# A change to a kernel

A Trainium2 kernel in raw Bass. Each change is traced through the code before it is run; then its result is given, and at the end why.

## The inputs

From the reference program:

~~~python
D_MODEL = 1024
BATCH = 1
SEQ = 256
DEPTH = 4
N_MIXERS = 3
N_LAYERS_A = (DEPTH + 2) // 3
N_LAYERS_B = (DEPTH + 1) // 3
N_LAYERS_C = DEPTH // 3
A_HEADS = 8
A_DK = 128
A_DV = 128
A_QK_W = A_HEADS * A_DK
A_V_W = A_HEADS * A_DV
A_CONV = 4
A_CHUNK = 64
A_IN_W = 2 * A_QK_W + 2 * A_V_W + 2 * A_HEADS
B_DH = 64
B_HEADS = D_MODEL // (2 * B_DH)
B_BLOCK = 128
REL_BUCKETS = 32
REL_MAX_DIST = 128
C_CHUNK = 128
C_HALF = 2 * D_MODEL
C_GROUPS = 8
C_GW = C_HALF // C_GROUPS
N_EXPERTS = 16
N_GROUPS = 4
EXPERTS_PER_GROUP = N_EXPERTS // N_GROUPS
TOP_K = 2
D_EXPERT = 512
DN_ALPHA = (2 * DEPTH) ** 0.25
DN_BETA = (8 * DEPTH) ** -0.25
EPS = 1e-5
kernel_name = "hybrid_deltanet_diffattn_gmlp_groupmoe"
_drawn_inputs = setup_inputs
def setup_inputs(seed: int = 0) -> dict:
    key = jax.random.key(seed)
    ks = iter(jax.random.split(key, 40))
    f32 = jnp.float32
    def nrm(shape, scale):
        return jax.random.normal(next(ks), shape, f32) * scale
    def gain(shape):
        return 1.0 + nrm(shape, 0.02)
    nA, nB, nC = N_LAYERS_A, N_LAYERS_B, N_LAYERS_C
    a_decay = jax.random.uniform(next(ks), (nA, A_HEADS), f32, 1.0, 16.0)
    dt = jnp.exp(jax.random.uniform(next(ks), (nA, A_HEADS), f32, math.log(1e-3), math.log(1e-1)))
    return {
        "x": nrm((BATCH, SEQ, D_MODEL), 1.0),
        "ln_mix_g": gain((DEPTH, D_MODEL)),
        "ln_mix_b": nrm((DEPTH, D_MODEL), 0.02),
        "ln_ffn_g": gain((DEPTH, D_MODEL)),
        "ln_ffn_b": nrm((DEPTH, D_MODEL), 0.02),
        "a_w_in": nrm((nA, D_MODEL, A_IN_W), D_MODEL ** -0.5),
        "a_conv": nrm((nA, A_CONV, 2 * A_QK_W + A_V_W), A_CONV ** -0.5),
        "a_a_log": jnp.log(a_decay),
        "a_dt_bias": dt + jnp.log(-jnp.expm1(-dt)),
        "a_norm_g": gain((nA, A_DV)),
        "a_w_out": nrm((nA, A_V_W, D_MODEL), A_V_W ** -0.5 * DN_BETA),
        "b_w_in": nrm((nB, D_MODEL, 3 * D_MODEL), D_MODEL ** -0.5),
        "b_lambda": nrm((nB, 4, B_DH), 0.1),
        "b_norm_g": gain((nB, 2 * B_DH)),
        "b_w_out": nrm((nB, D_MODEL, D_MODEL), D_MODEL ** -0.5 * DN_BETA),
        "rel_bias": nrm((REL_BUCKETS, B_HEADS), 0.2),
        "c_w_in": nrm((nC, D_MODEL, 2 * C_HALF), D_MODEL ** -0.5),
        "c_ln_g": gain((nC, C_HALF)),
        "c_ln_b": nrm((nC, C_HALF), 0.02),
        "c_w_s": nrm((nC, C_GROUPS, C_CHUNK, C_CHUNK), C_CHUNK ** -0.5),
        "c_b_s": gain((nC, C_GROUPS, C_CHUNK)),
        "c_w_out": nrm((nC, C_HALF, D_MODEL), C_HALF ** -0.5 * DN_BETA),
        "w_router": nrm((D_MODEL, N_EXPERTS), D_MODEL ** -0.5),
        "router_bias": nrm((N_EXPERTS,), 0.01),
        "e_w1": nrm((DEPTH, N_EXPERTS, D_MODEL, D_EXPERT), D_MODEL ** -0.5),
        "e_w3": nrm((DEPTH, N_EXPERTS, D_MODEL, D_EXPERT), D_MODEL ** -0.5),
        "e_w2": nrm((DEPTH, N_EXPERTS, D_EXPERT, D_MODEL), D_EXPERT ** -0.5 * DN_BETA),
    }
def setup_inputs(seed=0):
    import zlib
    import numpy as np
    out = dict(_drawn_inputs(seed))
    spreads = {}
    factors = {'a_norm_g': 2.977, 'b_norm_g': 3.091, 'c_ln_g': 21.365, 'c_ln_b': 46.419, 'c_b_s': 14.085}
    for name, (base, spread) in spreads.items():
        noise = np.random.default_rng([zlib.crc32(name.encode()), seed]).standard_normal(out[name].shape)
        drawn = base * np.exp(spread * noise) if base else spread * noise
        out[name] = __import__('jax').numpy.asarray(drawn.astype(out[name].dtype))
    for name, factor in factors.items():
        out[name] = (out[name] * factor).astype(out[name].dtype)
    return out
~~~

## The kernel

This version passes the check below. Parts that the changes do not touch are left out, as marked.

~~~python
import math
from contextlib import ExitStack
import concourse.bass as bass
from concourse import mybir
F32 = mybir.dt.float32
ACT = mybir.ActivationFunctionType
ALU = mybir.AluOpType
AX = mybir.AxisListType.X
P = 128
D = 1024
SEQ = 256
TT = SEQ // P
KC = D // P
# ... lines 14 to 16 left out
E = 16
# ... lines 18 to 24 left out
BIG = 1e30
LEVELS = 6
CAP = 64
PASS_STEPS = 10
GATHER_STEPS = 3
# ... lines 30 to 35 stand in the diff
C_ID, C_NEG, C_LV, C_IDC, C_CUM, C_BLK, C_TRI, C_CD = 0, 128, 192, 576, 640, 768, 896, 1024
C_IOTA = C_CD + 2 * E
C_FOLD = C_IOTA + 2 * CAP
C_SLOT = C_FOLD + E
Q = 32
# ... lines 41 to 47 left out
class Turns:
    def __init__(self):
        self.count = [0] * 8
        self.at = {}
    def take(self, bank, *key):
        self.at[key] = (bank, self.count[bank])
        self.count[bank] += 1
    def loop(self, key, per_pass, passes):
        self.at[key] = list(self.count)
        self.count = [c + n * passes for c, n in zip(self.count, per_pass)]
def plan(kinds, with_moe, w):
    turns, units = Turns(), []
# ... lines 60 to 62 left out
        for tt in range(TT):
            for g in range(2):
                turns.take(2 + g, "oT", i, tt, g)
        for nh in range(2):
# ... lines 67 to 69 left out
    for k in range(KC):
        turns.take(k, "ht", 0, k)
    turns.take(0, "cols")
    turns.take(1, "relrow")
    for i, kind in enumerate(kinds):
# ... lines 75 to 137 left out
        else:
# ... lines 139 to 150 left out
                turns.take(g % 4, "uT", i, g)
            for nh in range(2):
                for tt in range(TT):
                    turns.take(4 + 2 * tt + nh, "y", i, tt, nh)
# ... lines 155 to 165 stand in the diff
            for k in range(KC):
                turns.take(CG_BANKS[k], "cg", i, k)
            turns.loop(("moe", i), PAIR_TURNS, E // 2)
            units.append(("moe", i))
        if i < len(kinds) - 1:
            for k in range(KC):
                turns.take(k, "ht", 2 * i + 2, k)
    return turns.at, units
# ... lines 174 to 176 left out
def place_units(units):
# ... lines 178 to 180 left out
    def put(key, src, slot, after):
        times[slot] += 2 if src is None and (key[2] < 4 or slot == HALVES) else 1
# ... lines 183 to 185 left out
    for src, last in units:
# ... lines 187 to 197 left out
        for slot, after in soon:
            put((i,) + waiting.pop(0), None, slot, after)
        put((i,) + second, None, COMPACT, ends[ALL_KINDS[i]])
        for slot, after in free[len(soon):] + [(LATE, None)]:
            put((i,) + waiting.pop(0), None, slot, after)
        free = []
        for p in range(E // 2):
            for step, part in enumerate(((0, 1), (2, 3), None, (4,), (5,))):
                if part is None:
# ... lines 207 to 217 left out
def trunk(nc, w, out, kinds=ALL_KINDS, with_moe=True):
    at, units = plan(kinds, with_moe, w)
    loads, where = place_units(units)
    n_layers = len(kinds)
    with ExitStack() as ctx:
        def sb(name, shape):
            return ctx.enter_context(nc.sbuf_tensor(name, shape, F32))
        def sem(name):
            return ctx.enter_context(nc.semaphore(name))
# ... lines 227 to 229 left out
        HT = sb("HT", [P, KC, SEQ])
        gB = sb("gB", [P, D])
        bB = sb("bB", [P, D])
        K_ = sb("consts_sb", [P, C_SB])
        ident = K_[:, C_ID:C_ID + P]
# ... lines 235 to 240 left out
        fold = K_[:, C_FOLD:C_FOLD + E]
# ... lines 242 to 251 left out
        lncols = sb("lncols", [P, P])
# ... lines 253 to 265 left out
        wr = sb("wr", [P, KC, 2 * E])
# ... lines 267 to 278 left out
        before = sb("before", [P, 2, 8 + E])
# ... lines 280 to 292 left out
        EGB, S = view(15360, HEADS, P), view(16384, HEADS, P)
# ... lines 294 to 330 left out
        logitT = work[:, 6144:6144 + SEQ]
# ... lines 332 to 334 left out
        XH = view(0, TT, D)
        rt = view(8192, 8, TT * E)
# ... lines 337 to 351 left out
        bank = [ctx.enter_context(nc.psum_tensor(f"bank{b}", [P, 512], F32)) for b in range(8)]
# ... lines 353 to 364 left out
        toep_in = sem("toep_in")
        cpar_in = sem("cpar_in")
        consts_set = sem("consts_set")
        var_ready = sem("var_ready")
# ... lines 369 to 374 stand in the diff
        spots_ready = sem("spots_ready")
        rows_out = sem("rows_out")
        rows_back = sem("rows_back")
        selb_step = sem("selb_step")
# ... lines 379 to 432 left out
        def wait_data(eng, *key):
            b, n = at[key]
            eng.wait_ge(filled[b], n + 1)
            return bank[b]
        def wait_copy(eng, *key):
            b, n = at[key]
            eng.wait_ge(drained[b], n + 1)
        def reads(j, tt, c, hg):
# ... lines 441 to 446 stand in the diff
        block = ctx.enter_context(nc.Block())
        @block.sync
        def _(sp):
            def load(s, src):
                sp.dma_start(ring[s][:, :, :], src).then_inc(slot_in[s], 16)
            def load_expert(s, i, p, q, skip=()):
                if q < 4:
                    e, m = p * 2 + q // 2, 4 * (q % 2)
                    flat_slot = [x[:, c * 2048:(c + 1) * 2048] for x in pieces[s] for c in range(2 // len(pieces[s]))]
                    parts = [(flat_slot[n], w[name][i, e].rearrange("(p m) n -> p m n", p=P)[:, m:m + 4, :]) for n, name in enumerate(("e_w1", "e_w3"))]
                else:
                    src = w["e_w2"][i, p * 2 + q % 2].rearrange("(p m) n -> p m n", p=P)
                    share = 4 // len(pieces[s])
                    parts = [(piece, src[:, c * share:(c + 1) * share, :]) for c, piece in enumerate(pieces[s])]
                for c, (piece, src) in enumerate(parts):
# ... lines 462 to 465 left out
            def release(last):
                if last[0] == "moe":
                    _, i, p, step = last
                    if p and step == 1:
                        sp.wait_ge(filled[4], at[("moe", i)][4] + p)
                    elif (p, step) == (E // 2 - 1, STEPS):
                        sp.wait_ge(filled[4], at[("moe", i)][4] + E // 2)
                    else:
                        sp.wait_ge(weights_read, p * STEPS + ((STEPS * (E // 2) - 1) * i + step))
                elif last[0] == "gathered":
                    b, n = at[("cg", last[1], KC - 1)]
                    sp.wait_ge(filled[b], n + 1)
                    sp.wait_ge(h_ready, 4 * last[1] + 4)
                else:
                    b, n = at[last]
# ... lines 481 to 485 left out
            for key, src, slot, after in loads:
                if key == 1:
                    sp.wait_ge(rows_for_cols, N_ROWS)
                if after is not None:
                    release(after)
                if after is not None and after[0] == "moe" and after[1] == brought:
# ... lines 492 to 495 left out
                if after is None and slot == LATE:
                    b, n = at["y", key[0], TT - 1, 1]
# ... lines 498 to 521 left out
        last_phase = phases[-1][0]
# ... lines 523 to 525 left out
        def _(pool):
# ... lines 527 to 529 left out
            pool.memset(wr[:, :, E:], 0.0).then_inc(consts_set, 1)
            pool.memset(epsc[:, 0:1], EPS).then_inc(consts_set, 1)
            pool.memset(epsc[:, 1:2], L2EPS).then_inc(consts_set, 1)
            for k in range(KC):
                wait_data(pool, "ht", 0, k)
# ... lines 535 to 537 left out
            def residual(phase, which, i):
# ... lines 539 to 545 left out
                if which and with_moe:
                    pool.wait_ge(spots_ready, i + 1)
                    for n in range(2):
                        for tt in range(TT):
                            pool.indirect_dma_start(choice_rows, bass.IndirectOffsetOnAxis(ap=spots[:, n * TT + tt:n * TT + tt + 1], axis=0),
                                                    XH[:, tt, :], None).then_inc(rows_out, 16)
# ... lines 552 to 554 left out
                if not which:
                    for k in range(KC):
                        wait_data(pool, "ht", phase, k)
                else:
                    pool.wait_ge(xhat_ready, 6 * i + 4)
# ... lines 560 to 618 left out
            for i, kind in enumerate(kinds):
# ... lines 620 to 626 left out
        def _(act):
            own = Chain(act, a_chain)
            a = nc.scalar.activation
            act.dma_start(ident, w["consts"][:, C_ID:C_ID + P]).then_inc(ident_in, 16)
            rows = [(convrows[:, j, :], w["a_conv"][j].rearrange("t (c p) -> (t c) p", p=P)) for j in range(2)]
            for n, name in enumerate(("ln_mix_g", "ln_mix_b")):
                rows.append((mixrows[DEPTH * n:DEPTH * n + DEPTH, :], w[name]))
            for n, name in enumerate(("ln_ffn_g", "ln_ffn_b")):
# ... lines 635 to 648 left out
            small.append((wr[:, :, 0:E], w["w_router"].rearrange("(p k) n -> p k n", p=P)))
# ... lines 650 to 655 left out
            def ht_chunks(phase):
                for k in range(0, KC, 2):
                    ps = wait_data(act, "ht", phase, k)
                    c = (0 if phase % 2 else 2) * 32 + (phase - 1) // 2 * 8 + k
                    emptied(a(HT[:, k, :], ps[:, 0:SEQ], ACT.Identity, scale=lncols[:, c:c + 1],
                              bias=lncols[:, c + 32:c + 33]), "ht", phase, k)
            ln_count = 0
# ... lines 663 to 672 stand in the diff
                    a(rs[:, 0, ts], mv[:, ts, 1], ACT.Sqrt, bias=epsc[:, 0:1]).then_inc(rstd_ready, 1)
            def heads_root(nn, tt):
                ahead(ACT.Sqrt)
                act.wait_ge(ss_ready, 2 * nn + tt + 1)
                a(ssq[:, 2, tt, :], ssq[:, 0, tt, :], ACT.Sqrt, bias=epsc[:, 0:1], scale=1.0 / P).then_inc(rms_ready, 1)
            def heads_out_T(i, tt, dst):
                ps = wait_data(act, "oT", i, tt, 0)
                emptied(a(dst(tt)[:, 0:4, :], wide(ps[:, :]), ACT.Copy), "oT", i, tt, 0)
            def delta(i, j, nn):
                def rates():
                    emptied(a(abr[:, 0:2, :, :].rearrange("p k t h -> p t k h"),
                              wait_data(act, "ab", i)[:, 0:32].rearrange("p (t k h) -> p t k h", t=TT, k=2), ACT.Copy), "ab", i)
                    act.wait_ge(ab_mid, 2 * j + 1)
                    own.link(a(abr[:, 4, :, :], abr[:, 3, :, :], ACT.Exp, scale=-1.0))
                    own.then(a(abr[:, 5, :, :], abr[:, 1, :, :], ACT.Exp, scale=-1.0))
                    own.then(a(abr[:, 4, :, :], abr[:, 4, :, :], ACT.Ln, bias=1.0))
                    a(gsc[:, 7, 0, :], alog[:, j, :], ACT.Exp).then_inc(ab_exp, 1)
                def rel_rows():
                    emptied(a(relrow[:, :], wait_data(act, "relrow")[0:HEADS, 0:TOEP], ACT.Copy), "relrow")
# ... lines 692 to 697 left out
                def tap(c):
# ... lines 699 to 705 left out
                    a(dst, ps[:, 0:SEQ], ACT.Copy, scale=convcols[:, j, 72 + c:73 + c]).then_inc(tap_ready, 1)
                for c in range(17):
# ... lines 708 to 712 left out
                    if c == 9:
                        emptied(a(rateT, wait_data(act, "abq", i)[:, 0:SEQ], ACT.Copy), "abq", i)
                    if c == 13:
                        rates()
                for c in range(16, 24):
# ... lines 718 to 722 left out
                    emptied(a(lnr[n % 2], ps[:, :], ACT.Ln, bias=epsc[:, 1:2]), "ss", i, n)
                    wait_copy(act, "ss", i, n)
                    a(lnr[n % 2], lnr[n % 2], ACT.Exp, scale=-0.5).then_inc(rnorm, 1)
# ... lines 726 to 734 left out
                a(gsc[:, 5, :, :], gsc[:, 3, :, :], ACT.Exp).then_inc(gexp, 1)
                for tt in range(TT):
                    for hg in range(2):
# ... lines 738 to 740 left out
                        a(half(EGB, hg), wide(ps[:, :]), ACT.Exp).then_inc(egb_ready, 1)
# ... lines 742 to 804 left out
            def attention(i, j):
                if j == 0:
                    act.wait_ge(lam_dot, 1)
                    a(lm[:, 2:4], lm[:, 0:2], ACT.Exp).then_inc(lam_exp, 1)
                for c in range(16):
                    ps = wait_data(act, "qkT", i, c)
                    emptied(a((bq, bk)[c // 8][:, c % 8, :], ps[:, 0:SEQ], ACT.Copy, scale=0.125 if c < 8 else 1.0), "qkT", i, c)
                def v_in(tt, nh):
                    emptied(a(Vb[:, tt, nh * 512:(nh + 1) * 512], wait_data(act, "v", i, tt, nh)[:, :], ACT.Copy), "v", i, tt, nh)
                for h in range(HEADS + 2):
                    if h < HEADS:
                        act.wait_ge(nmax, HEADS * j + h + 1)
                        for m in range(2):
                            a(L[h % 2][:, m, 0:P], L[h % 2][:, m, 0:P], ACT.Exp, bias=sm[:, h, m:m + 1], accum_out=sm[:, h, 4 + m:5 + m])
                            ins = a(L[h % 2][:, m, P:TOEP], L[h % 2][:, m, P:TOEP], ACT.Exp, bias=sm[:, h, 2 + m:3 + m], accum_out=sm[:, h, 6 + m:7 + m])
# ... lines 820 to 822 left out
                    if 1 <= h <= HEADS:
# ... lines 824 to 826 left out
                        emptied(a(PT[(h - 1) % 2], ps[:, 0:TOEP], ACT.Copy), "pT", i, h - 1)
                    if h >= 2:
                        g = h - 2
                        emptied(a(bO[:, g, :], wait_data(act, "ob", i, g)[:, 0:SEQ], ACT.Copy), "ob", i, g)
            def gmlp(i, j):
                for k in range(KC):
                    wait_data(act, "ht", 2 * i, k)
# ... lines 834 to 836 left out
                for u in (4, 5, 6, 7, 0, 1, 2, 3):
# ... lines 838 to 841 left out
                    if u == 7:
                        ln_rstd()
                for g in range(0, 8, 2):
                    ps = wait_data(act, "uT", i, g)
                    emptied(a(uT[:, 2 * g:2 * g + 2, :], ps[:, :].rearrange("p (a b) -> p a b", a=2), ACT.Copy), "uT", i, g)
# ... lines 847 to 856 left out
                act.dma_start(bB[:, :], bcast(w[b][i], D)).then_inc(rows_in, 16)
            def toeplitz():
                act.wait_ge(rel_out, 16)
                act.dma_start(flip, w["consts"][:, C_FLIP:C_ALL]).then_inc(toep_in, 16)
                for lo, n, off in ((0, P, P), (P, SEQ, 0)):
# ... lines 862 to 869 stand in the diff
                def pair(it, lead):
                    more = GATHER_STEPS if lead else 0
                    counted = [act.value_load(counts[0:1, bass.ds(it * 2 + j, 1)], min_val=0, max_val=SEQ) for j in range(2)]
                    def turned(j):
                        b = 2 + j
                        act.wait_ge(filled[b], it * 3 + (first[b] + 2))
                        a(hT[j], bank[b][:, SEQ:].rearrange("p (m c) -> p m c", m=4), ACT.Copy).then_inc(drained[b], 1)
                    for j in range(2):
# ... lines 878 to 881 left out
                        a(sil[j][CAP:, :], bank[b][0:CAP, :], ACT.Silu).then_inc(silu_h, 1)
                        with act.If(counted[j] > CAP):
                            with act.Fori(1, PASSES) as n:
                                with act.If(counted[j] > n * Q + Q):
                                    b0 = act.snap(steps_done)
                                    act.wait_ge(baton, b0 + (more + 2))
                                    a(m_sil[CAP:, 0:SEQ], bank[5][0:CAP, 0:SEQ], ACT.Silu).then_inc(baton, 1)
                                    act.wait_ge(baton, b0 + (more + 5))
                                    a(m_turned[:, 0:SEQ + P], bank[6][:, 0:SEQ + P], ACT.Copy).then_inc(baton, 1)
                                    act.wait_ge(baton, b0 + (more + 7))
                                    a(m_y, bank[7][:, :], ACT.Copy).then_inc(baton, 1)
                                    act.reg_add(steps_done, steps_done, PASS_STEPS + more)
                    for j in range(2):
                        if lead or j:
                            turned(j)
                        if lead and j:
                            for k in range(1, KC, 2):
# ... lines 899 to 902 left out
                                emptied(a(xc[:, k, 0:2 * SEQ], ps[:, :], ACT.Identity, scale=lncols[:, c:c + 1], bias=lncols[:, c + 32:c + 33]), "cg", i, k)
                    for j in range(2):
                        b = 2 + j
                        act.wait_ge(filled[b], it * 3 + (first[b] + 3))
                        for nh in range(2):
                            ins = a(y_[CAP * j:CAP * (j + 1), nh * 512:(nh + 1) * 512], bank[b][nh * CAP:(nh + 1) * CAP, :], ACT.Copy)
# ... lines 909 to 916 left out
            for i, kind in enumerate(kinds):
# ... lines 918 to 922 left out
                    attention(i, j)
                    for tt in range(TT):
                        heads_root(nn, tt)
                        heads_out_T(i, tt, lambda n: bOT[:, :, n * P:(n + 1) * P])
                    nn += 1
# ... lines 928 to 936 stand in the diff
                    ln_rstd(TT)
                if 1 in kinds[i + 1:i + 2]:
                    toeplitz()
                if i < n_layers - 1:
                    ht_chunks(2 * i + 2)
        @block.vector
        def _(dve):
            v = nc.vector
            own = Chain(dve, v_chain)
            def ht_chunks(phase):
                for k in range(0 if phase == 0 else 1, KC, 1 if phase == 0 else 2):
                    ps = wait_data(dve, "ht", phase, k)
                    if phase == 0:
                        emptied(v.tensor_copy(HT[:, k, :], ps[:, 0:SEQ]), "ht", phase, k)
                    else:
                        c = (0 if phase % 2 else 2) * 32 + (phase - 1) // 2 * 8 + k
                        emptied(v.tensor_scalar(HT[:, k, :], ps[:, 0:SEQ], lncols[:, c:c + 1], lncols[:, c + 32:c + 33],
                                                ALU.mult, ALU.add), "ht", phase, k)
# ... lines 955 to 966 left out
            def root(ts):
                dve.wait_ge(rstd_ready, rsq)
                c = slice(ts[0], ts[-1] + 1)
# ... lines 970 to 976 left out
            def normalise(phase, tt):
                for kh in range(2):
                    dst = src = H[:, tt, kh * 512:(kh + 1) * 512]
                    ready = xhat_ready
                    if phase % 2:
                        dst = XH[:, tt, kh * 512:(kh + 1) * 512].rearrange("t (k p) -> t k p", p=P)
                        src = H[:, tt, :].rearrange("t (p k) -> t k p", k=KC)[:, 4 * kh:4 * kh + 4, :]
                    elif tt:
                        src, ready = bank[6 + kh][:, :], drained[6 + kh]
                    v.tensor_scalar(dst, src, mv[:, tt, 0:1], rs[:, 3, tt:tt + 1], ALU.subtract, ALU.mult).then_inc(ready, 1)
            def layer_norm(phase):
                i = phase // 2 - 1
                first = at[("moe", i)]
                def bank_stats(tt, nh):
                    b = 4 + 2 * tt + nh
                    dve.wait_ge(filled[b], first[b] + E // 2)
                    if tt == 0:
                        dve.wait_ge(drained[b], first[b] + E // 2 - 1)
                        sl = H[:, 0, nh * 512:(nh + 1) * 512]
                        v.tensor_tensor(sl, bank[b][:, :], sl, ALU.add).then_inc(drained[b], 1)
                        dve.wait_ge(drained[b], first[b] + E // 2)
                        block_stats(H, 0, nh)
                    else:
                        own.then(v.bn_stats(stats[:, tt, 6 * nh:6 * nh + 6], bank[b][:, :]))
# ... lines 1001 to 1007 left out
                if phase == last_phase:
                    dve.wait_ge(rows_in, 32 * len(phases))
                    for tt in range(TT):
                        if tt:
                            root((tt,))
                        for nh in range(2):
                            c = slice(nh * 512, (nh + 1) * 512)
                            src = bank[6 + nh][:, :] if tt else H[:, tt, c]
# ... lines 1016 to 1022 left out
            def add_mixed(i, out_T):
                for tt in range(TT):
                    for nh in range(2):
# ... lines 1026 to 1028 left out
                        wait_copy(dve, "y", i, tt, nh)
                        block_stats(H, tt, nh)
                        if out_T is not None and (tt, nh) == (0, 0):
                            heads_out_T(i, 1, out_T)
                        if nh:
# ... lines 1034 to 1039 stand in the diff
            def heads_sums(X2, tt):
                own.wait()
                v.tensor_reduce(ssq[:, 0, tt, :], X2, AX, ALU.add).then_inc(ss_ready, 1)
            def heads_gain(O_, gain, tt):
                own.then(v.tensor_tensor(O_(tt), O_(tt), gain(tt), ALU.mult))
            def heads_scale(nn, O_, scale, tt):
                dve.wait_ge(rms_ready, 2 * nn + tt + 1)
                own.link(v.reciprocal(ssq[:, 1, tt, :], ssq[:, 2, tt, :]))
                own.link(v.tensor_scalar(ssq[:, 3, tt, :], ssq[:, 1, tt, :], scale, None, ALU.mult))
# ... lines 1049 to 1052 left out
            def delta(i, j, nn):
# ... lines 1054 to 1125 left out
                def inverse(tt):
# ... lines 1127 to 1147 left out
                    for hg in range(2):
                        wait_copy(dve, "R", i, tt, LEVELS - 1, hg)
                        v.tensor_tensor(half(X, hg), half(X, hg), beta(6, tt, slice(4 * hg, 4 * hg + 4)), ALU.mult).then_inc(scaled_rows, 1)
                    for hg in range(2):
                        ps = wait_data(dve, "XF", i, tt, hg)
                        v.tensor_tensor(half(Tig, hg), chunked(ps[:, 0:256]), beta(4, tt, slice(4 * hg, 4 * hg + 4)), ALU.mult).then_inc(tig_ready, 1)
# ... lines 1154 to 1248 left out
            def route(i):
                wait_copy(dve, "rt", i)
# ... lines 1251 to 1284 left out
            def experts(i, nres):
# ... lines 1286 to 1297 left out
                def pair_x(g):
                    sl = x_[:, 4 * g:4 * g + 4, :]
                    v.tensor_tensor(sl, bank[g][:, :].rearrange("p (k c) -> p k c", k=4),
                                    lncols[:, g_col + 4 * g:g_col + 4 * g + 4].unsqueeze(2).to_broadcast([P, 4, 2 * CAP]), ALU.mult).then_inc(x_scaled, 1)
# ... lines 1302 to 1347 left out
                def scattered(s):
                    for b in range(4, 8):
                        dve.wait_ge(drained[b], s + first[b])
                        dve.wait_ge(filled[b], s + (first[b] + 1))
                        v.tensor_tensor(part(b), bank[b][:, :], part(b), ALU.add).then_inc(drained[b], 1)
                def pair(it, lead):
# ... lines 1354 to 1383 left out
                    for j in range(2):
# ... lines 1385 to 1391 left out
                        v.tensor_tensor(by_m(h_[j]), bank[b][CAP:, :], sil[j][CAP:, :], ALU.mult).then_inc(drained[b], 1)
# ... lines 1393 to 1398 left out
                        with dve.If(counted[j] > CAP):
                            with dve.Fori(1, PASSES) as n:
                                with dve.If(counted[j] > n * Q + Q):
# ... lines 1402 to 1404 left out
                                    if lead:
                                        dve.wait_ge(baton, b0 + 2)
                                        v.tensor_tensor(m_x, bank[4][:, 0:SEQ].rearrange("p (k c) -> p k c", k=KC), columns(g_col, Q), ALU.mult).then_inc(baton, 1)
# ... lines 1408 to 1410 left out
                                    v.tensor_tensor(by_m(m_h[:, 0:SEQ]), bank[5][CAP:, 0:SEQ], m_sil[CAP:, 0:SEQ], ALU.mult).then_inc(baton, 1)
# ... lines 1412 to 1417 left out
                    if lead:
                        for k in range(0, KC, 2):
# ... lines 1420 to 1422 left out
                            emptied(v.tensor_scalar(xc[:, k, 0:2 * SEQ], ps[:, :], lncols[:, g_col + k:g_col + k + 1],
                                                    lncols[:, b_col + k:b_col + k + 1], ALU.mult, ALU.add), "cg", i, k)
# ... lines 1425 to 1441 left out
            ht_chunks(0)
            ps = wait_data(dve, "cols")
            v.tensor_copy(lncols[:, 64:], ps[:, 64:P])
            v.tensor_copy(lncols[:, 0:64].rearrange("p (r k) -> p k r", k=KC), ps[:, 400:464].rearrange("p (k r) -> p k r", k=KC))
# ... lines 1446 to 1451 left out
            for i, kind in enumerate(kinds):
# ... lines 1453 to 1469 left out
                            heads_out_T(i, 0, out_T)
                    nn += 1
                else:
                    gmlp(i, j)
# ... lines 1474 to 1481 stand in the diff
                    layer_norm(2 * i + 2)
                    nres += 1
                if i < n_layers - 1:
                    ht_chunks(2 * i + 2)
        @block.tensor
        def _(pe):
            mm, tr = nc.tensor.matmul, nc.tensor.transpose
            unit_n = 0
            def fill(*key):
                b, n = at[key]
                if n:
                    pe.wait_ge(drained[b], n)
                return bank[b]
            def done(ins, *key):
                ins.then_inc(filled[at[key][0]], 1)
# ... lines 1497 to 1503 left out
            def ht_chunks(phase):
                if phase and phase % 2 == 0:
                    i = phase // 2 - 1
                    for tt, ks in ((0, range(6)), (1, range(6)), (0, (6, 7)), (1, (6, 7))):
                        for k in ks:
                            if tt == 0:
                                pe.wait_ge(xhat_ready, 6 * i + 5 + k // 4)
                                fill("ht", phase, k)
                            elif k % 4 == 0:
                                b = 6 + k // 4
                                pe.wait_ge(drained[b], at[("moe", i)][b] + E // 2)
                            ins = tr(bank[k][:, tt * P:(tt + 1) * P], H[:, tt, k * P:(k + 1) * P], ident)
                            if tt == TT - 1:
                                done(ins, "ht", phase, k)
                    return
                src = XH if phase % 2 else H
                pss = [fill("ht", phase, k) for k in range(KC)]
                for tt in range(TT):
                    if phase == 0:
                        pe.wait_ge(x_ready[tt], 16)
                    for k in range(KC):
                        if phase and k % 4 == 0:
                            pe.wait_ge(xhat_ready, 6 * (phase // 2) + 2 * tt + k // 4 + 1)
# ... lines 1527 to 1532 stand in the diff
                        wait_copy(pe, "ht", phase, k)
                    ins = mm(dst[:, 0:SEQ], wt[:, k, n * P:(n + 1) * P], HT[:, k, :], start=k == 0, stop=k == KC - 1)
                return ins
            def toks(dst, wt, tt, phase=None):
                for k in range(KC):
                    if phase is not None:
                        wait_copy(pe, "ht", phase, k)
                    ins = mm(dst[:, :], HT[:, k, tt * P:(tt + 1) * P], wt[:, k, :], start=k == 0, stop=k == KC - 1)
                return ins
            def turn_out(i, nn, tt, heads):
                pe.wait_ge(o_ready, 2 * nn + tt + 1)
                for g in range(2):
                    ps = fill("oT", i, tt, g)
                    for h in range(4 * g, 4 * g + 4):
                        ins = tr(ps[:, (h % 4) * P:(h % 4 + 1) * P], heads(h, tt), ident)
                    done(ins, "oT", i, tt, g)
            def heads_out(i, nn, heads, turned):
                wts = [next_unit(), None]
                for tt in range(TT):
                    for nh in range(2):
                        if (tt, nh) == (0, 1):
                            wts[1] = next_unit()
                        ps = fill("y", i, tt, nh)
                        for h in range(HEADS):
                            if nh == 0 and h % 4 == 0:
# ... lines 1558 to 1563 stand in the diff
                def rates():
                    pe.wait_ge(params_in, N_PARAMS)
                    ps = fill("abq", i)
                    for k in range(KC):
                        q = slice(Q * (k % 4), Q * (k % 4) + 16)
                        ins = mm(ps[q, 0:SEQ], wab[:, j, k, :], HT[:, k, :], start=k < 4, stop=k >= 4, skip_group_check=True)
                    done(ins, "abq", i)
                def fold_rates():
                    pe.wait_ge(masks_in, 16)
                    ps = fill("ab", i)
                    wait_copy(pe, "abq", i)
                    for tt in range(TT):
                        ins = mm(ps[:, tt * E:(tt + 1) * E], rateT[:, tt * P:(tt + 1) * P], fold, start=True, stop=True)
                    done(ins, "ab", i)
                for u in range(6):
                    wt = next_unit()
                    for c in range(4 * u, 4 * u + 4):
                        if (i, u) == (0, 0):
                            pe.wait_ge(first_in[c], 16)
                        done(rows(fill("conv", i, c), wt, c % 4, None if c else 2 * i), "conv", i, c)
                        if c >= 16:
                            n = c - 16
                            ps = fill("ss", i, n)
                            pe.wait_ge(squares, 8 * j + n + 1)
                            done(mm(ps[:, :], ones[:, :], sq[n % 2], start=True, stop=True), "ss", i, n)
                    if u == 1 and i == 0:
                        pe.wait_ge(params_in, N_PARAMS)
                        done(mm(fill("relrow")[0:HEADS, 0:TOEP], rel33[:, :], onehot, start=True, stop=True), "relrow")
# ... lines 1592 to 1595 left out
                ps = fill("G", i)
# ... lines 1597 to 1599 left out
                done(ins, "G", i)
                def prologue(tt, between):
                    ts = slice(tt * P, (tt + 1) * P)
                    for hg in range(2):
                        ps = fill("GB", i, tt, hg)
                        for h in range(4 * hg, 4 * hg + 4):
                            ins = mm(ps[:, (h % 4) * P:(h % 4 + 1) * P], abr[:, 7, tt, h:h + 1].to_broadcast([P, P]), cum, start=True, stop=True)
                        done(ins, "GB", i, tt, hg)
                    pe.wait_ge(qk_normed, 8 * j + 8)
                    for key, right in (("kk", kT), ("qk", qT)):
                        ps = fill(key, i, tt)
                        for h in range(HEADS):
                            for c in range(2):
                                cs = slice(tt * P + CHUNK * c, tt * P + CHUNK * (c + 1))
                                ins = mm(ps[rows_of(c), h * CHUNK:(h + 1) * CHUNK], kT[:, h, cs], right[:, h, cs], start=True, stop=True)
                        done(ins, key, i, tt)
# ... lines 1616 to 1728 left out
            def attention(i, j):
# ... lines 1730 to 1757 left out
                for h in range(HEADS):
# ... lines 1759 to 1764 left out
                    ps = fill("pT", i, h)
                    pe.wait_ge(pa_ready, HEADS * j + h + 1)
                    for b in range(3):
                        ins = tr(ps[:, b * P:(b + 1) * P], PA[h % 2][:, b * P:(b + 1) * P], ident)
                    done(ins, "pT", i, h)
# ... lines 1770 to 1775 left out
            def gmlp(i, j):
                for u in (4, 5, 6, 7, 0, 1, 2, 3):
                    wt = next_unit()
                    for tt in range(TT):
                        done(toks(fill("z", i, u, tt), wt, tt, 2 * i if (u, tt) == (4, 0) else None), "z", i, u, tt)
                    if u == 7:
                        pe.wait_ge(cpar_in, 48)
                        for g in range(2):
                            ps = fill("wsT", i, g)
                            for n in range(4):
                                ins = tr(ps[:, n * P:(n + 1) * P], ws[:, 4 * g + n, :], ident)
                            done(ins, "wsT", i, g)
                for g in range(2):
                    wait_copy(pe, "wsT", i, g)
                for tt in range(TT):
                    pe.wait_ge(v_ln, 2 * j + tt + 1)
                    for g2 in range(4):
                        ps = fill("mix", i, tt, g2)
                        for g in (2 * g2, 2 * g2 + 1):
                            ins = mm(ps[:, (g % 2) * 256:(g % 2 + 1) * 256], wsT[:, g, :], v_[:, tt, g * 256:(g + 1) * 256], start=True, stop=True)
                        done(ins, "mix", i, tt, g2)
# ... lines 1797 to 1799 left out
                for g in range(8):
                    ps = fill("uT", i, g)
                    for n in range(2):
                        for tt in range(TT):
                            c = n * SEQ + tt * P
                            ins = tr(ps[:, c:c + P], u_[:, tt, (2 * g + n) * P:(2 * g + n + 1) * P], ident)
                    done(ins, "uT", i, g)
                for g in range(8):
                    wait_copy(pe, "uT", i, g)
                for nh in range(2):
                    pss = [fill("y", i, tt, nh) for tt in range(TT)]
# ... lines 1811 to 1830 stand in the diff
                mm(ps[:, 0:2 * E], tri, rt[:, 7, :], start=True, stop=False, skip_group_check=True)
                mm(ps[:, E:3 * E], ones[:, :], mask[0].unsqueeze(1).to_broadcast([P, 2, E]), start=False, stop=False, skip_group_check=True)
                done(mm(ps[:, 2 * E:3 * E], ones[:, :], mask[1], start=False, stop=True, skip_group_check=True), "rank", i)
                def gather(g):
                    for k in range(4):
                        for tt in range(TT):
                            ins = mm(bank[g][:, k * 2 * CAP:(k + 1) * 2 * CAP], XH[:, tt, (4 * g + k) * P:(4 * g + k + 1) * P], sel[:, tt, :],
# ... lines 1838 to 1840 left out
                def up(b, x, w1, w3, second_weights, later=None, then=None):
                    for k in range(KC):
                        if k == KC // 2:
                            second_weights()
                        if later is not None and k == then[0]:
                            later(*then[1:])
                        for lo, wt in ((0, w1), (CAP, w3)):
                            ins = mm(bank[b][lo:lo + CAP, :], x[:, k, :], wt[k], start=k == 0, stop=k == KC - 1, skip_group_check=True)
                            head = ins if k + lo == 0 else head
                    return head, ins
                def turn(b, h):
                    for m in range(4):
                        c = SEQ + m * CAP
                        ins = tr(bank[b][:, c:c + CAP], h[CAP:, m * P:(m + 1) * P], ident[CAP:, CAP:])
                        head = ins if m == 0 else head
                    return head, ins
                def narrow_up(b, x, w1, w3):
                    for k in range(KC):
                        for g in range(4):
                            ins = mm(bank[b][Q * g:Q * (g + 1), 0:SEQ], x[:, k, :], (w1, w3)[g // 2][k][:, g % 2 * SEQ:(g % 2 + 1) * SEQ],
                                     start=k == 0, stop=k == KC - 1, skip_group_check=True)
                    return ins
                def narrow_turn(b):
                    for tt in range(TT):
                        tr(bank[b][:, tt * P:(tt + 1) * P], m_selg[:, tt, :], ident)
                    for m in range(4):
                        for half in range(2):
                            ins = mm(bank[b][CAP * half:CAP * (half + 1), SEQ + Q * m:SEQ + Q * (m + 1)], m_h[CAP:, CAP * m:CAP * (m + 1)],
                                     ident[CAP:, CAP + Q * half:CAP + Q * (half + 1)], start=True, stop=True, skip_group_check=True)
                    return ins
                def narrow_down(b, w2):
                    h = m_turned[:, SEQ:SEQ + P].rearrange("p (m c) -> p m c", m=4)
                    for m in range(4):
                        for nh in range(2):
                            g = 2 * nh + m % 2
                            ins = mm(bank[b][Q * g:Q * (g + 1), :], h[:, m, :], w2[m][:, nh * 512:(nh + 1) * 512],
                                     start=m < 2, stop=m >= 2, skip_group_check=True)
                    return ins
                def down(b, h, w2, ms=range(4)):
                    for m in ms:
                        for nh in range(2):
                            ins = mm(bank[b][nh * CAP:(nh + 1) * CAP, :], h[:, m, :], w2[m][:, nh * 512:(nh + 1) * 512],
# ... lines 1883 to 1897 left out
                def scatter(s, last_wait=None, onto_h=()):
# ... lines 1899 to 1903 left out
                    for tt in range(TT):
                        for nh in range(2):
                            b = 4 + 2 * tt + nh
                            pe.wait_ge(drained[b], s + first[b])
                            if b == 7 and last_wait is not None:
                                last_wait(3, 1)
                            mm(bank[b][:, :], selgT[:, tt * P:(tt + 1) * P], y_[:, nh * 512:(nh + 1) * 512], start=tt not in onto_h, stop=True,
                               skip_group_check=tt in onto_h).then_inc(filled[b], 1)
# ... lines 1912 to 1922 left out
                def pair(it, lead):
# ... lines 1924 to 1927 left out
                    def pass_free(b, j):
                        if j and not lead:
                            pe.wait_ge(drained[b], it + first[b])
                        elif lead:
                            pe.wait_ge(drained[b], at[("cg", i, b - 4)][1])
                        else:
                            pe.wait_ge(drained[b], it + (first[b] - 1))
                    def second_half():
                        wait_copy(pe, "first", i, 1)
# ... lines 1937 to 2020 left out
            ht_chunks(0)
            pe.wait_ge(rows_for_cols, N_ROWS)
            pe.wait_ge(consts_set, 5)
            ps = fill("cols")
            tr(ps[:, 64:P], lnrows[:, :], ident[64:, 64:])
            for k in range(KC):
                tr(ps[:, 400 + 8 * k:408 + 8 * k], mixrows[:, k::KC], ident[0:2 * DEPTH, 0:2 * DEPTH])
            for j in range(2):
                tr(ps[:, P * (j + 1):P * (j + 1) + 96], convrows[:, j, :], ident[0:96, 0:96])
            done(tr(ps[:, 384:392], bsrow[:, :], ident[0:HEADS, 0:HEADS]), "cols")
            nn = 0
            for i, kind in enumerate(kinds):
# ... lines 2033 to 2036 left out
                elif kind == 1:
                    attention(i, j)
                    heads = lambda h, tt: bO[:, h, tt * P:(tt + 1) * P]
                    turn_out(i, nn, 0, heads)
                    heads_out(i, nn, heads, lambda h, tt: bOT[:, h, tt * P:(tt + 1) * P])
# ... lines 2042 to 2049 stand in the diff
                    ht_chunks(2 * i + 2)
N_PARAMS = 16 * 14
N_ROWS = 16 * 7
def constants():
    import numpy as np
# ... lines 2055 to 2098 left out
~~~

## The check

Each version is built for the chip and then run in the instruction-level simulator with its race detector on. The run must end, and the outputs must be finite and agree with the reference within bounds. A version can fail by a data race, a semaphore race, a deadlock, NaN or inf, wrong values, a read of memory that it has not written, or a refusal by the build. The simulator fills memory that was never written with NaN and refuses most reads of bytes that still belong to an earlier tile. The race detector takes semaphore waits and drains, with what follows from them, as order. Queue order serves between TensorE's matmuls and transposes, except in the row-tile case below; on another engine it does not order a compute instruction's write after an earlier compute instruction's read, whatever the distance. It also counts as data races, when nothing orders them, two engines on one PSUM bank and 32-partition quadrant, reads included; two matmuls from different row tiles of one tiling mode into one bank and quadrant; and two Pool instructions in which different Q7 cores both read or both write the same 16 partitions, the cores being counted from each operand's start partition. A wait on an engine's compute instruction covers its earlier compute instructions. Most reads of SBUF or PSUM bytes last written under another tensor's name are refused, padding included.

## Change 1, to the kernel above

~~~diff
--- before.py
+++ after.py
@@ -30,6 +30,9 @@
 PAIR_TURNS = (0, 0, 3, 3, 1, 1, 1, 1)
 CG_BANKS = (4, 5, 6, 7, 0, 1, 4, 5)
 XC = 2 * SEQ + CAP
+HT_BANKS = 6
+SECOND_TURNS = (2, 3, 0, 1, 4, 5, 6, 7)
+SECOND_READS = (2, 3, 4, 5, 0, 6, 1, 7)
 STEPS = 4
 REL_BUCKETS = 32
 TOEP = 384
@@ -155,11 +158,11 @@
                 for kh in range(2):
                     unit(wout[kh * 1024:(kh + 1) * 1024, nh * 512:(nh + 1) * 512].rearrange("(k p) n -> p k n", p=P),
                          ("y", i, TT - 1, nh))
-        for k in range(KC):
+        for k in range(HT_BANKS):
             turns.take(k, "ht", 2 * i + 1, k)
         if with_moe:
-            turns.take(2, "rtq", i)
-            turns.take(0, "rt", i)
+            turns.take(6, "rtq", i)
+            turns.take(7, "rt", i)
             turns.take(1, "rank", i)
             for n in range(2):
                 turns.take(n, "first", i, n)
@@ -369,6 +372,10 @@
         rstd_ready = sem("rstd_ready")
         xhat_ready = sem("xhat_ready")
         h_ready = sem("h_ready")
+        turned_first = sem("turned_first")
+        ht_first = sem("ht_first")
+        rtq_first = sem("rtq_first")
+        logit_first = sem("logit_first")
         mask_ready = sem("mask_ready")
         sel_ready = sem("sel_ready")
         spread_set = sem("spread_set")
@@ -441,6 +448,9 @@
             return 6 * j + 2 * (2 * tt + c - 1) + hg + 1
         def emptied(ins, *key):
             ins.then_inc(drained[at[key][0]], 1)
+        def turned_at(k, tt):
+            c = k // HT_BANKS * SEQ + tt * P
+            return bank[k % HT_BANKS][:, c:c + P]
         choice_rows = nc.dram_tensor("choice_rows", [2 * SEQ, D], F32, kind="Internal").ap()
         scratch = nc.dram_tensor("toeplitz_rows", [HEADS, TOEP], F32, kind="Internal").ap()
         lnp = {1: ("ln_mix_g", "ln_mix_b"), 0: ("ln_ffn_g", "ln_ffn_b")}
@@ -663,10 +673,26 @@
             def ahead(func):
                 own.link(a(warm[:, :], epsc[:, 0:1], func))
             rsq = 0
-            def ln_rstd(parts=1):
+            def first_half(i):
+                for k in range(KC):
+                    c = KC * i + k
+                    act.wait_ge(turned_first, KC * i + k + 1)
+                    a(HT[:, k, 0:P], turned_at(k, 0), ACT.Identity, scale=lncols[:, c:c + 1], bias=lncols[:, c + 32:c + 33]).then_inc(ht_first, 1)
+                act.wait_ge(rtq_first, i + 1)
+                a(logitT[:, 0:P], bank[at["rtq", i][0]][:, 0:P], ACT.Copy).then_inc(logit_first, 1)
+            def second_half(i):
+                for k in SECOND_READS[0::2]:
+                    wait_data(act, "ht", 2 * i + 1, k % HT_BANKS)
+                    c = KC * i + k
+                    ins = a(HT[:, k, P:], turned_at(k, 1), ACT.Identity, scale=lncols[:, c:c + 1], bias=lncols[:, c + 32:c + 33])
+                    if k:
+                        emptied(ins, "ht", 2 * i + 1, k % HT_BANKS)
+            def ln_rstd(parts=1, between=None):
                 nonlocal rsq
                 ahead(ACT.Sqrt)
                 for n in range(parts):
+                    if n and between is not None:
+                        between()
                     ts = slice(n, n + 1) if parts == TT else slice(0, TT)
                     rsq += 1
                     act.wait_ge(var_ready, rsq)
@@ -862,8 +888,7 @@
                     act.dma_start(TBr.rearrange("p (h k) -> p h k", h=HEADS)[:, :, lo:lo + n],
                                   bass.AP(tensor=scratch.tensor, offset=off, ap=[[1, P], [TOEP, HEADS], [1, n]])).then_inc(toep_in, 16)
             def experts(i):
-                ahead(ACT.Exp)
-                emptied(a(logitT, wait_data(act, "rtq", i)[:, 0:SEQ], ACT.Copy), "rtq", i)
+                emptied(a(logitT[:, P:], wait_data(act, "rtq", i)[:, P:SEQ], ACT.Copy), "rtq", i)
                 emptied(a(rt[:, 0, :], wait_data(act, "rt", i)[:, 0:TT * E], ACT.Exp, scale=-1.0), "rt", i)
                 wait_copy(act, "rank", i)
                 first = at[("moe", i)]
@@ -928,9 +953,9 @@
                 else:
                     gmlp(i, j)
                 rows_load(2 * i + 1, 1, i)
-                ln_rstd(TT)
-                if 2 * i + 1 != last_phase:
-                    ht_chunks(2 * i + 1)
+                ln_rstd(TT, lambda: first_half(i))
+                ahead(ACT.Exp)
+                second_half(i)
                 if with_moe:
                     experts(i)
                     rows_load(2 * i + 2, 0, i)
@@ -1034,6 +1059,13 @@
                             aggregate((tt,), 2)
                             root((tt,))
                             normalise(2 * i + 1, tt)
+            def second_half(i):
+                for k in SECOND_READS[1::2]:
+                    wait_data(dve, "ht", 2 * i + 1, k % HT_BANKS)
+                    c = KC * i + k
+                    ins = v.tensor_scalar(HT[:, k, P:], turned_at(k, 1), lncols[:, c:c + 1], lncols[:, c + 32:c + 33], ALU.mult, ALU.add)
+                    if k != 1:
+                        emptied(ins, "ht", 2 * i + 1, k % HT_BANKS)
             def heads_squares(O_, X2, tt):
                 own.wait()
                 own.then(v.tensor_tensor(X2, O_(tt), O_(tt), ALU.mult))
@@ -1474,8 +1506,7 @@
                     out_T = None
                 dve.wait_ge(h_ready, 2 * nres)
                 add_mixed(i, out_T)
-                if 2 * i + 1 != last_phase:
-                    ht_chunks(2 * i + 1)
+                second_half(i)
                 nres += 1
                 if with_moe:
                     experts(i, nres)
@@ -1527,6 +1558,20 @@
                         ins = tr(pss[k][:, tt * P:(tt + 1) * P], src[:, tt, k * P:(k + 1) * P], ident)
                         if tt == TT - 1:
                             done(ins, "ht", phase, k)
+            def first_turns(i):
+                for k in range(KC):
+                    if k < HT_BANKS:
+                        fill("ht", 2 * i + 1, k)
+                    if k % 4 == 0:
+                        pe.wait_ge(xhat_ready, 6 * i + k // 4 + 1)
+                    tr(turned_at(k, 0), XH[:, 0, k * P:(k + 1) * P], ident).then_inc(turned_first, 1)
+            def second_turns(i):
+                for k in SECOND_TURNS:
+                    if k in (2, 4):
+                        pe.wait_ge(xhat_ready, 6 * i + 2 + k // 4 + 1)
+                    ins = tr(turned_at(k, 1), XH[:, 1, k * P:(k + 1) * P], ident)
+                    if k > 1:
+                        done(ins, "ht", 2 * i + 1, k % HT_BANKS)
             def rows(dst, wt, n, phase=None):
                 for k in range(KC):
                     if phase is not None:
@@ -1558,6 +1603,8 @@
                                 wait_copy(pe, "oT", i, tt, h // 4)
                             if (tt, nh, h) == (0, 1, 4):
                                 turn_out(i, nn, 1, heads)
+                            if (tt, nh, h) == (1, 1, 4):
+                                first_turns(i)
                             ins = mm(ps[:, :], turned(h, tt), wts[nh][:, h, :], start=h == 0, stop=h == HEADS - 1)
                         done(ins, "y", i, tt, nh)
             def delta(i, j, nn):
@@ -1811,20 +1858,30 @@
                     wts = [next_unit(), next_unit()]
                     for tt in range(TT):
                         for k in range(16):
+                            if (nh, tt, k) == (1, 1, 11):
+                                first_turns(i)
                             ins = mm(pss[tt][:, :], uT[:, k, tt * P:(tt + 1) * P], wts[k // 8][:, k % 8, :], start=k == 0, stop=k == 15)
                         done(ins, "y", i, tt, nh)
             def experts(i):
                 ps = fill("rtq", i)
-                for k in range(KC):
-                    wait_copy(pe, "ht", 2 * i + 1, k)
-                    q = slice(2 * E * (k % 4), 2 * E * (k % 4 + 1))
-                    ins = mm(ps[q, 0:SEQ], wr[:, k, :], HT[:, k, :], start=k < 4, stop=k >= 4, skip_group_check=True)
-                done(ins, "rtq", i)
-                ps = fill("rt", i)
+                def scores(tt, ks):
+                    for n, k in enumerate(ks):
+                        if tt:
+                            wait_copy(pe, "ht", 2 * i + 1, k % HT_BANKS)
+                        q = slice(2 * E * (k % 4), 2 * E * (k % 4 + 1))
+                        ins = mm(ps[q, tt * P:(tt + 1) * P], wr[:, k, :], HT[:, k, tt * P:(tt + 1) * P], start=n < 4, stop=n >= 4, skip_group_check=True)
+                    return ins
+                def turned_scores(tt):
+                    return mm(pt[:, tt * E:(tt + 1) * E], logitT[:, tt * P:(tt + 1) * P], fold, start=True, stop=True)
+                pe.wait_ge(ht_first, KC * (i + 1))
+                scores(0, range(KC)).then_inc(rtq_first, 1)
+                pt = fill("rt", i)
+                pe.wait_ge(logit_first, i + 1)
+                turned_scores(0)
+                second_turns(i)
+                done(scores(1, SECOND_READS), "rtq", i)
                 wait_copy(pe, "rtq", i)
-                for tt in range(TT):
-                    ins = mm(ps[:, tt * E:(tt + 1) * E], logitT[:, tt * P:(tt + 1) * P], fold, start=True, stop=True)
-                done(ins, "rt", i)
+                done(turned_scores(1), "rt", i)
                 ps = fill("rank", i)
                 pe.wait_ge(mask_ready, i + 1)
                 mask = [rt[:, 7, tt * E:(tt + 1) * E] for tt in range(TT)]
@@ -2042,8 +2099,6 @@
                     nn += 1
                 else:
                     gmlp(i, j)
-                if 2 * i + 1 != last_phase:
-                    ht_chunks(2 * i + 1)
                 if with_moe:
                     experts(i)
                 if i < n_layers - 1:
~~~

### Trace

1. The hunks, in order.
   - Constants: `HT_BANKS = 6`, `SECOND_TURNS`, `SECOND_READS`.
   - Plan: phase 2i+1 takes `"ht"` turns on banks 0 to 5 only. `rtq` moves from bank 2 to bank 6, and `rt` from bank 0 to bank 7.
   - Four new semaphores: `turned_first`, `ht_first`, `rtq_first`, `logit_first`.
   - `turned_at(k, tt)` maps a chunk to a bank and columns.
   - Scalar: `first_half` (HT token half 0, logitT columns 0:128), `second_half`, and a `between` hook in `ln_rstd`. `experts` copies only `logitT[:, P:]`. The main loop is rewired.
   - Vector: `second_half` replaces `ht_chunks(2i+1)`.
   - Tensor: `first_turns`, placed inside the last `y` group, and `second_turns`, placed in `experts`. `scores` and `turned_scores` replace the full-width router matmuls. The old `ht_chunks(2i+1)` call goes.

2. Layout of `turned_at`. For k = 0, tt = 0: bank 0, columns 0:128. For k = 5, tt = 1: bank 5, columns 128:256. For k = 6, tt = 0: c = 256, bank 0, columns 256:384. For k = 7, tt = 1: c = 384, bank 1, columns 384:512. All sit inside 512 fp32 columns, and no two chunks overlap. Banks 0 and 1 hold two chunks each (0 with 6, 1 with 7).

3. Can `first_turns` deadlock inside the last `y` group?
   - It waits `xhat_ready` at 6i+1 and 6i+2, which `normalise` raises for tt = 0. That needs `y` (0,0) and (0,1), issued earlier in both `heads_out` and the gmlp loop, and the scalar engine's n = 0 root, which comes before `between`.
   - In `first_half` the scalar engine waits `turned_first` up to 8i+8, then `rtq_first`. The tensor engine reaches that increment after finishing `y` (1,1), without needing the second root.
   - `fill("rtq")` needs bank 6 drained of `y` (1,0), which the vector engine does before its tt = 1 root.

   No cycle appears.

4. First-half data. The scalar engine waits `turned_first` ≥ 8i+k+1, so chunk k is turned.
   - Could it read bank k while the tensor engine writes the same bank? For k = 0 it may read bank 0 columns 0:128 once `turned_first` is 8i+1, while chunk 6 is turned into bank 0 columns 256:384.
   - Only `if k < HT_BANKS` calls `fill`, and chunk 6 has no wait on `ht_first`. Its tensor write and the scalar read of chunk 0 share bank 0 and all quadrants, with nothing ordering them. Chunk 7 against the read of chunk 1 is alike.
   - The Trainium skill's PSUM page says two engines on one bank and quadrant collide even at disjoint columns. Five transposes lie between, and `k == 4` waits on `xhat_ready` 6i+2; neither orders the scalar read. This is a first open conflict.

5. Router accumulation. `scores(0, range(8))` starts k = 0..3 on quadrants 0..3 and stops on 4..7. For `SECOND_READS` = (2,3,4,5,0,6,1,7) the quadrants k%4 are 2,3,0,1,0,2,1,3: the first four start each quadrant once, and the last four close each once.
   - The start clears bits over the bank but leaves columns 0:128 intact, and `logit_first` has already been waited on. The bank 7 pair of `turned_scores` is likewise two complete groups.
   - Tensor reads of HT half 0 follow `ht_first` ≥ 8(i+1), so all eight scalar writes are covered.

6. `second_turns` order is 2,3,0,1,4,5,6,7, with waits 6i+3 at k = 2 and 6i+4 at k = 4. Chunks 0 and 1 do not call `done`; chunk 6 raises `filled[0]` and chunk 7 raises `filled[1]`. Each bank is therefore announced once, after both its chunks. Writes follow `logit_first`, after all first-half reads.

7. Who reads which chunk in the second half?
   - Scalar: `SECOND_READS[0::2]` = 2, 4, 0, 1.
   - Vector: `SECOND_READS[1::2]` = 3, 5, 6, 7.
   - Bank 0 is thus read by scalar (k = 0, columns 128:256) and by vector (k = 6, columns 384:512). Bank 1 is read by scalar (k = 1) and by vector (k = 7).

   Does something order the two? Both wait only `wait_data(..., k % HT_BANKS)`, which for bank 0 is the same `filled[0]` value. Neither waits on the other's drain. In each engine's sequence this is the third read, so both are released by the same transpose of chunk 6. All 128 partitions are used by both. These are two engines reading one bank and quadrant unordered, which the check counts as a data race.

8. The drain counts. Scalar: `if k:` skips k = 0 and increments for k = 1, on `drained[1]`. Vector: `if k != 1:` is always true in 3,5,6,7, so k = 6 raises `drained[0]` and k = 7 raises `drained[1]`.
   - `drained[0]` rises once, from the vector read alone; `drained[1]` rises twice for one turn.
   - In `scores(1, ...)` the fifth item, k = 0, waits `drained[0]`. That shows only the vector write of chunk 6, so the tensor read of `HT[:, 0, P:]` is unordered with the scalar write of it.
   - Later, k = 1 waits `drained[1]` at n+1, which either engine's increment can meet. Later counts on bank 1 are one ahead, a semaphore fault that follows the bank 0 conflict.

9. Remaining places. The new operands are legal: scalar and vector read PSUM with one tensor input each, and HT is in SBUF. `ahead(ACT.Exp)` only moves. Other users of odd-phase `"ht"` keys may stand in lines left out; the printed pool wait on `"ht"` in `residual` is under `not which`, the even phases.

10. Forecast. The unordered bank accesses come first: the scalar read of chunk 0 beside the tensor turn of chunk 6, then scalar and vector together on banks 0 and 1 on essentially every schedule, with the HT chunk 0 read unguarded. The doubled `drained[1]` is met later. A data race is expected to be reported.

Verdict before the run: it fails with a data race (chance of passing: 3 in 100).

### Result

The version failed with a data race.

~~~text
PsumBankConflict: PSUM bank conflict (core 0): Activation READ(bank0) and the earlier PE WRITE(bank0) both use PSUM bank 0, partitions 0-31, and nothing orders them: the earlier instruction is PE instruction #956 and engine Activation is only synchronized with PE instructions through #950.
Prior Instruction I-9057 :  PE Matmult out=[dt.float32@bank0_set+256:[[512, 128], [1, 128]]] in=[dt.float32@consts_sb_set:[[1240, 128], [1, 128]], dt.float32@work_set+768:[[18432, 128], [1, 128]]] start_tensor_calc=True stop_tensor_calc=True is_transpose=True tile_size=(128, 128) tile_position=(0, 0)  update:S[turned_first]++1
Current Instruction I-1391 : ACT Activation wait:S[turned_first]>=1 out=[dt.float32@HT_set:[[2048, 128], [1, 128]]] in=[dt.float32@bank0_set:[[512, 128], [1, 128]], dt.float32@lncols_set+32:[[128, 128], [1, 1]], dt.float32@lncols_set:[[128, 128], [1, 1]], 0] func=ActivationFunctionType.Identity  update:S[ht_first]++1
~~~

## Trying a fix

Step 4 found it: Activation I-1391 reads chunk 0 at turned_first 1 while PE I-9057 turns chunk 6 into bank0+256. The read must wait for all eight turns. Steps 7 and 8 are mended too: SECOND_READS must give each shared bank one reader.

~~~diff
--- before.py
+++ after.py
@@ -33,5 +33,5 @@
 HT_BANKS = 6
 SECOND_TURNS = (2, 3, 0, 1, 4, 5, 6, 7)
-SECOND_READS = (2, 3, 4, 5, 0, 6, 1, 7)
+SECOND_READS = (2, 3, 4, 5, 0, 1, 6, 7)
 STEPS = 4
 REL_BUCKETS = 32
@@ -677,5 +677,5 @@
                 for k in range(KC):
                     c = KC * i + k
-                    act.wait_ge(turned_first, KC * i + k + 1)
+                    act.wait_ge(turned_first, KC * (i + 1))
                     a(HT[:, k, 0:P], turned_at(k, 0), ACT.Identity, scale=lncols[:, c:c + 1], bias=lncols[:, c + 32:c + 33]).then_inc(ht_first, 1)
                 act.wait_ge(rtq_first, i + 1)
~~~

Every first-half read now follows chunks 6 and 7. The scalar engine takes 2, 4, 0, 6 and the vector engine 3, 5, 1, 7, so each shared bank has one reader and one increment, raised by its last read. The scores still open and close each quadrant once. The longer wait needs nothing from the scalar engine after its first root, so no deadlock appears. The remaining risk is a left-out line tied to the old banks or counts. Chance of passing: 85 in 100.

The patched version passed the check.

The pass bears out both edits together, though neither was tested alone, nor on a chip. The patch cures the fault but over-orders. "The read must wait for all eight turns" is too strong: chunk 0 needs seven, and chunks 2 to 5 could be read earlier in another order. That overlap of scalar reads with later turns is given up.

## Why change 1 failed

The deciding rule is the check's and the PSUM page's: two engines on one bank and quadrant collide even at disjoint columns. The page records error 1004 and wrong read data, so a chip would be exposed when the two accesses overlap. That overlap was not run on one.

In the kernel before the change each odd-phase chunk had its own bank, and `wait_data` on `"ht"` came after that bank's last transpose.

The trace in hindsight. The forecast of a data race was right. Step 4 decided it, naming the exact pair in the message.

Step 7's second conflict and step 8's counts recount correctly, but the failing run stopped earlier and showed neither. The patched version has neither fault: scalar reads 2, 4, 0, 6 and vector reads 3, 5, 1, 7, giving each shared bank one second-half reader and one drain increment.

The new order also keeps step 5's result: the quadrants come as 2, 3, 0, 1, 0, 1, 2, 3, so each is started once and closed once.

Step 3's finding of no cycle fits the pass, which keeps the same placement. Step 9's remark that the pool wait belongs to even phases rests on call sites left out.

To carry over. When a change packs two chunks into one PSUM bank, check, for each 32-partition quadrant that both use, that every read of one chunk is ordered against another engine's write of the other chunk, either way round: the read waits for the write, or the write waits for the read. Check too that one engine reads both or the two readers are ordered.
